# A change to a kernel

A Trainium2 kernel in raw Bass. Each change is traced through the code before it is run; then its result is given, and at the end why.

## The inputs

From the reference program:

~~~python
D_MODEL = 2048
BATCH = 1
SEQ = 256
DEPTH = 1
CHUNK = 64
EPS = 1e-6
ATTN_WIDTH = D_MODEL // 2
HEAD_DIM = 64
N_Q_HEADS = ATTN_WIDTH // HEAD_DIM
N_KV_HEADS = max(1, N_Q_HEADS // 8)
Q_PER_KV = N_Q_HEADS // N_KV_HEADS
WINDOW = 128
WINDOW_CHUNKS = max(1, WINDOW // CHUNK)
KEY_BLOCK = WINDOW_CHUNKS * CHUNK
RET_WIDTH = D_MODEL - ATTN_WIDTH
RET_HEAD_DIM = 256
N_RET_HEADS = RET_WIDTH // RET_HEAD_DIM
D_FF = 4 * D_MODEL
KV_WIDTH = N_KV_HEADS * HEAD_DIM
IN_COLS = ATTN_WIDTH + 2 * KV_WIDTH + 4 * RET_WIDTH
N_MOD = 6
kernel_name = "hybrid_swa_sink_retention_block"
_drawn_inputs = setup_inputs
def setup_inputs(seed: int = 0) -> dict:
    key = jax.random.key(seed)
    ks = jax.random.split(key, 16)
    f32 = jnp.float32
    nrm = lambda k, shape, s: jax.random.normal(k, shape, f32) * s
    return {
        "x": nrm(ks[0], (BATCH, SEQ, D_MODEL), 1.0),
        "c": nrm(ks[1], (BATCH, D_MODEL), 1.0),
        "w_ada": nrm(ks[2], (DEPTH, D_MODEL, N_MOD * D_MODEL), 0.5 * D_MODEL ** -0.5),
        "b_ada": nrm(ks[3], (DEPTH, N_MOD * D_MODEL), 0.01),
        "g_mix": 1.0 + nrm(ks[4], (DEPTH, D_MODEL), 0.02),
        "w_in": nrm(ks[5], (DEPTH, D_MODEL, IN_COLS), D_MODEL ** -0.5),
        "beta_attn": 1.0 + nrm(ks[6], (DEPTH, ATTN_WIDTH), 0.02),
        "sinks": nrm(ks[7], (DEPTH, N_Q_HEADS), 1.0),
        "g_ret": 1.0 + nrm(ks[8], (DEPTH, RET_WIDTH), 0.02),
        "w_out": nrm(ks[9], (DEPTH, D_MODEL, D_MODEL), D_MODEL ** -0.5),
        "g_ffn": 1.0 + nrm(ks[10], (DEPTH, D_MODEL), 0.02),
        "w1": nrm(ks[11], (DEPTH, D_MODEL, D_FF), D_MODEL ** -0.5),
        "w2": nrm(ks[12], (DEPTH, D_FF, D_MODEL), D_FF ** -0.5),
        "g_final": 1.0 + nrm(ks[13], (D_MODEL,), 0.02),
    }
def setup_inputs(seed=0):
    import zlib
    import numpy as np
    out = dict(_drawn_inputs(seed))
    spreads = {}
    factors = {'b_ada': 2.878,
     'g_mix': 5.408,
     'beta_attn': 25.723,
     'sinks': 8.0,
     'g_ret': 38.336,
     'g_ffn': 18.901,
     'g_final': 7.88}
    for name, (base, spread) in spreads.items():
        noise = np.random.default_rng([zlib.crc32(name.encode()), seed]).standard_normal(out[name].shape)
        drawn = base * np.exp(spread * noise) if base else spread * noise
        out[name] = __import__('jax').numpy.asarray(drawn.astype(out[name].dtype))
    for name, factor in factors.items():
        out[name] = (out[name] * factor).astype(out[name].dtype)
    return out
~~~

## The kernel

This version passes the check below. Parts that the changes do not touch are left out, as marked.

~~~python
from contextlib import ExitStack
import numpy as np
import concourse.bass as bass
from concourse import mybir
F32 = mybir.dt.float32
F32R = mybir.dt.float32r
ACT = mybir.ActivationFunctionType
ALU = mybir.AluOpType
AX_X = mybir.AxisListType.X
P = 128
D = 2048
T = 256
TT = T // P
KT = D // P
CHUNK = 64
HEAD = 64
KV_COLS = 128
ATTN = D // 2
RET_HEAD = 256
RET_HEADS = (D - ATTN) // RET_HEAD
PAIRS = ATTN // P
FF = 4 * D
EPS = 1e-6
IN_COLS = ATTN + 2 * KV_COLS + 4 * (D - ATTN)
G = 2048
STAGES = 4
FEAT_COLS = 256
TOK_COLS = 512
STRIPS = D // TOK_COLS
# ... lines 30 to 35 left out
JOBS = [("feat", KV0)]
# ... lines 37 to 42 left out
J_Q, J_QKR, J_GR, J_VR, J_OA, J_OR, J_MLP = 1, 5, 13, 15, 17, 21, 25
N_GROUPS = [4 if kind == "tok" else 2 for kind, _ in JOBS]
FIRST = [sum(N_GROUPS[:j]) for j in range(len(JOBS) + 1)]
SUPER = FF // D
G_MLP = FIRST[J_MLP]
F_JOBS = D // FEAT_COLS
B_GROUPS = 2 * F_JOBS
T_GROUPS = 4
SH1, SC1, GT1, SH2, SC2, GT2 = (n * D for n in range(6))
FIRST_UNITS = [(SC1, 0), (SH1, 1)]
POOL_UNITS = [(GT1, 0), (SH2, 1), (SC2, 1), (GT2, 0)]
PRE = 2 * KT
ADA_WIDE = 40
ADA_BEFORE_MLP = 3 * KT + 2
VEC_PIECES = [(0, 0), (0, 1), (0, 2), (0, 3), (1, 0), (1, 1)]
POOL_PIECES = [(1, 2), (1, 3)]
V_MIX, V_FFN, V_BETA, V_GRET, V_C = 0, 16, 32, 40, 48
def key_count(t):
    return P * (t + 1)
def build(nc, x, c, w_ada, b_ada, g_mix, w_in, beta_attn, sinks, g_ret, w_out, g_ffn, w1, w2,
          g_final, consts, decay_in, out):
    with ExitStack() as ctx:
        base = 16512
        place = {"at": base}
        def region(kib):
            at = place["at"]
            place["at"] += int(kib * 1024)
            return at
        def sb(name, shape, dt, offset):
            return nc.alloc_sbuf_tensor_at(name, shape, dt, offset=offset)
        def sem(name):
            return ctx.enter_context(nc.semaphore(name))
# ... lines 75 to 129 left out
        ps_job = ctx.enter_context(nc.psum_tensor("ps_job", [P, 4, 512], F32))
        ps = ctx.enter_context(nc.psum_tensor("ps", [P, 4, 512], F32))
# ... lines 132 to 145 left out
        h_ready, mod_hi, act_ready = map(sem, ("h_ready", "mod_hi", "act_ready"))
        kv_spread, kv_ready, scaled_keys = map(sem, ("kv_spread", "kv_ready", "scaled_keys"))
        scores_done, logits_ready, exp_done, probs_ready = map(sem, ("scores_done", "logits_ready", "exp_done", "probs_ready"))
        probs_turned, probs_T_ready, pv_done, att_hi, att_ready = map(
            sem, ("probs_turned", "probs_T_ready", "pv_done", "att_hi", "att_ready"))
        qk_done, qk_decayed, gate_exp, ret_done, ret_normed = map(
            sem, ("qk_done", "qk_decayed", "gate_exp", "ret_done", "ret_normed"))
# ... lines 153 to 166 left out
        def group_source(j, q):
            kind, c0 = JOBS[j]
            if kind == "feat":
                return w_in_v[:, 8 * q:8 * q + 8, c0:c0 + FEAT_COLS]
            if kind == "tok":
                return w_in_v[:, 4 * q:4 * q + 4, c0:c0 + TOK_COLS]
            k0 = 4 * q + (PAIRS if kind == "out_ret" else 0)
            return w_out_v[:, k0:k0 + 4, c0:c0 + TOK_COLS]
        def ada_before(g):
            if g <= ADA_WIDE:
                return g
            return min(ADA_BEFORE_MLP, ADA_WIDE + (g - ADA_WIDE) * 2 // 3)
        def pair_at(g, step):
            b, odd = divmod(g - step - FIRST[J_QKR], 2)
            return b if not odd and 0 <= b < PAIRS else None
        ada_slots = [ada[:, 0, :], ada[:, 1, :], x_sb[:, 0, :], x_sb[:, 1, :]]
        def ada_slot(n):
            return n % 4 if n < ADA_WIDE else n % 2
        def ada_fill(n):
            return n // 4 + 1 if n < ADA_WIDE else ADA_WIDE // 4 + (n - ADA_WIDE) // 2 + 1
# ... lines 187 to 194 left out
            def load_group(src, slot, read):
                sp.wait_ge(lo_ready, read)
                sp.dma_start(stage[:, slot, :].rearrange("p (k n) -> p k n", k=src.shape[1]), src).then_inc(stage_full[slot], 16)
# ... lines 198 to 204 left out
            def w1_groups(row, g0):
                for u in range(4):
                    src = w1_v[:, 8 * (u % 2):8 * (u % 2) + 8, bass.ds(row + FEAT_COLS * (u // 2), FEAT_COLS)]
                    g = g0 + u
                    load_group(src, (G_MLP + u) % STAGES, PRE + g - STAGES + 1)
            def w1_block(s, g0):
                with sp.Fori(0, F_JOBS // 2) as m:
                    w1_groups(s * D + m * (2 * FEAT_COLS), g0 + m * 4)
            def w2_block(s, g0):
                with sp.Fori(0, STRIPS) as n:
                    for q in range(T_GROUPS):
                        src = w2_v[:, bass.ds(s * KT + 4 * q, 4), bass.ds(n * TOK_COLS, TOK_COLS)]
                        g = g0 + n * T_GROUPS + q
                        load_group(src, (G_MLP + q) % STAGES, PRE + g - STAGES + 1)
# ... lines 219 to 225 left out
            def store(t, n):
                sp.dma_start(out_v[:, t, n * TOK_COLS:(n + 1) * TOK_COLS], x_sb[:, t, n * TOK_COLS:(n + 1) * TOK_COLS]).then_inc(out_stored, 16)
# ... lines 228 to 237 left out
            def start_sum(col, a):
                nonlocal zeroed
                nc.gpsimd.memset(acc[:, a, :], 0.0).then_inc(acc_zeroed, 1)
                zeroed += 1
                pool.wait_ge(acc_zeroed, zeroed)
                pool.dma_start(acc[0:1, a, :], b_ada[0:1, col:col + D]).then_inc(bias_loaded[a], 16)
                biased[a] += 1
            for col, a in FIRST_UNITS:
                start_sum(col, a)
            nc.gpsimd.memset(ones[:, :], 1.0).then_inc(ones_set, 1)
            def load_tile(n):
                u, k = n // KT, n % KT
                col = POOL_UNITS[u][0]
                pool.dma_start(ada_slots[ada_slot(n)], w_ada[0, k * P:(k + 1) * P, col:col + D]).then_inc(ada_full[ada_slot(n)], 16)
            pool.wait_ge(lo_ready, PRE - STAGES)
            load_tile(0)
            load_tile(1)
            pool.wait_ge(normed, 1)
            load_tile(2)
            load_tile(3)
            for u, (col, a) in enumerate(POOL_UNITS):
                if col == GT2:
                    pool.wait_ge(gate_spread, STRIPS)
                else:
                    pool.wait_ge(mod_summed, u + 1)
                start_sum(col, a)
                pool.wait_ge(bias_loaded[a], 16 * biased[a])
                for k in range(KT):
                    n = u * KT + k
                    pool.wait_ge(ada_scaled, n + 1)
                    nc.gpsimd.tensor_tensor(acc[:, a, :], ada_slots[ada_slot(n)], acc[:, a, :], ALU.add).then_inc(ada_used, 1)
                    pool.wait_ge(ada_used, n + 1)
                    if n < ADA_WIDE - 2:
                        load_tile(n + 4)
                    elif n == ADA_WIDE - 1:
                        pool.dma_start(x_sb[:, :, :], x_v).then_inc(x_reloaded, 16)
                    elif ADA_WIDE <= n < KT * len(POOL_UNITS) - 2:
                        load_tile(n + 2)
                    if n == 3 * KT + 3:
                        pool.wait_ge(squares, 2 + 2 * STRIPS)
                        nc.gpsimd.memset(f_acc[:, :, :], 0.0).then_inc(f_zeroed, 1)
            pool.wait_ge(gfin_loaded, 16)
            for i, (t, n) in enumerate(POOL_PIECES):
                cols = slice(n * TOK_COLS, (n + 1) * TOK_COLS)
                pool.wait_ge(act_scaled, i + 1)
                nc.gpsimd.tensor_tensor(x_sb[:, t, cols], x_sb[:, t, cols], acc[:, 1, cols], ALU.mult).then_inc(pool_out, 1)
        @block.scalar
        def _(act):
            act.dma_start(vec_rows[V_MIX:V_MIX + KT, :], g_mix.rearrange("a (k p) -> (a k) p", p=P)).then_inc(vec_loaded, 16)
            act.dma_start(vec_rows[V_FFN:V_FFN + KT, :], g_ffn.rearrange("a (k p) -> (a k) p", p=P)).then_inc(vec_loaded, 16)
            act.dma_start(vec_rows[V_BETA:V_BETA + 8, :], beta_attn.rearrange("a (k p) -> (a k) p", p=P)).then_inc(vec_loaded, 16)
            act.dma_start(vec_rows[V_GRET:V_GRET + 8, :], g_ret.rearrange("a (k p) -> (a k) p", p=P)).then_inc(vec_loaded, 16)
            act.dma_start(vec_rows[V_C:V_C + KT, :], c.rearrange("a (k p) -> (a k) p", p=P)).then_inc(vec_loaded, 16)
            act.dma_start(cst[:, :], consts).then_inc(cst_loaded, 16)
            act.dma_start(x_sb[:, :, :], x_v).then_inc(x_loaded, 16)
            act.dma_start(sink_row, sinks.to_broadcast([P, 16])).then_inc(sinks_loaded, 16)
            act.wait_ge(x_loaded, 16)
            for t in range(TT):
                nc.scalar.activation(act_hl[:, 4 * t:4 * t + 4, :], x_sb[:, t, :].rearrange("p (k n) -> p k n", k=4), ACT.Square,
                                     accum_out=sq_sum[:, t:t + 1]).then_inc(squares, 1)
            def root(dst, src, n):
                act.wait_ge(var_ready, n)
                nc.scalar.activation(dst, src, ACT.Sqrt).then_inc(std_ready, 1)
            root(std, mean_sq, 1)
            for r in range(8):
                act.wait_ge(turned, r + 1)
                nc.scalar.activation(xn_T[:, 2 * r:2 * r + 2, :], ps[:, r % 4, :].rearrange("p (k n) -> p k n", k=2),
                                     ACT.Copy).then_inc(turned_out, 1)
            def round_group(g, slot, ring, i_fill):
                act.wait_ge(stage_full[slot], 16 * i_fill)
                if not isinstance(g, int) or g >= 2:
                    act.wait_ge(group_used, g - 1)
                nc.scalar.activation(w_hi[:, ring, :], stage[:, slot, :], ACT.Copy).then_inc(hi_ready, 1)
            def static_group(g):
                round_group(g, g % STAGES, g % 2, (PRE + g) // STAGES + 1)
            static_group(0)
            for q in range(4):
                act.wait_ge(h_ready, 4 * q + 4)
                if q == 0:
                    act.wait_ge(squares, 2)
                nc.scalar.activation(act_hl[:, 4 * q:4 * q + 4, 0:T], xn_T[:, 4 * q:4 * q + 4, :], ACT.Copy).then_inc(mod_hi, 1)
            static_group(1)
            def copy_gate(n, spread):
                act.wait_ge(gate_spread, spread)
                if spread > 1:
                    act.wait_ge(x_updated, spread - 1)
                nc.scalar.activation(tmp.rearrange("p a n -> p (a n)"), ps[:, n % 2, :], ACT.Copy).then_inc(gate_copied, 1)
            squared = [TT]
            def row_squares(n, junk):
                act.wait_ge(x_updated, (squared[0] - TT) // TT + 1)
                for t in range(TT):
                    act.wait_ge(squares, squared[0])
                    nc.scalar.activation(junk, x_sb[:, t, n * 512:(n + 1) * 512], ACT.Square,
                                         accum_out=sq_sum[:, 4 * t + n:4 * t + n + 1]).then_inc(squares, 1)
                    squared[0] += 1
            def copy_cross(used, pair):
                act.wait_ge(group_used, used)
                nc.scalar.activation(tmp[:, :, :], ps_job[:, 2 * pair:2 * pair + 2, T:2 * T], ACT.Copy).then_inc(cross_copied, 1)
            def scale_tile(slot, k, fill):
                act.wait_ge(ada_full[slot], 16 * fill)
                nc.scalar.activation(ada_slots[slot], ada_slots[slot], ACT.Copy, scale=vec_T[:, bass.ds(V_C + k, 1)]).then_inc(ada_scaled, 1)
            def exps(b):
                act.wait_ge(logits_ready, b + 1)
                for t in range(TT):
                    nk, at = key_count(t), 256 * t
                    for e in range(2):
                        s = slice(at + e * nk, at + (e + 1) * nk)
                        i = 2 * t + e
                        nc.scalar.activation(probs[b % 2][:, s], probs[b % 2][:, s], ACT.Exp, bias=nmax[:, i:i + 1], accum_out=p_sum[:, i:i + 1]).then_inc(exp_done, 1)
                nc.scalar.activation(p_sink, d_sink, ACT.Exp).then_inc(exp_done, 1)
            def copy_probs_T(b):
                act.wait_ge(probs_turned, b + 1)
                if b:
                    act.wait_ge(pv_done, b)
                nc.scalar.activation(probs_T[:, 256:768], ps[:, 2, :], ACT.Copy).then_inc(probs_T_ready, 1)
                nc.scalar.activation(probs_T[:, 0:256], ps[:, 3, 0:256], ACT.Copy).then_inc(probs_T_ready, 1)
            def attention_head(b):
                act.wait_ge(pv_done, b + 1)
                if b == 0:
                    act.wait_ge(act_ready, 4)
                nc.scalar.activation(attn_hl[:, b, 0:T], ps[:, 3, 256:512], ACT.Copy, scale=vec_T[:, V_BETA + b:V_BETA + b + 1]).then_inc(att_hi, 1)
            def retention_head(h):
                act.wait_ge(ret_turned, h + 1)
                if h == 0:
                    act.wait_ge(group_used, FIRST[J_OA])
                for e in range(2):
                    k = 2 * h + e
                    nc.scalar.activation(act_hl[:, PAIRS + k, 0:T], ps[:, h, e * T:(e + 1) * T], ACT.Copy,
                                         scale=vec_T[:, V_GRET + k:V_GRET + k + 1]).then_inc(ret_hi, 1)
            for j in range(J_MLP):
                for q in range(N_GROUPS[j]):
                    g = FIRST[j] + q
                    if g >= 2:
                        static_group(g)
                    if q == 1 and j >= 1 and JOBS[j - 1][0] == "feat":
                        if j == 2:
                            act.wait_ge(kv_spread, 2)
                        if j >= 2:
                            act.wait_ge(evacuated, j - 1)
                        copy_cross(FIRST[j], (j - 1) % 2)
                    if j == 2 and q == 1:
                        act.wait_ge(kv_spread, 1)
                        nc.scalar.activation(k_dup[:, :, :], ps[:, 0, :].rearrange("p (k n) -> p k n", k=2), ACT.Copy,
                                             scale=float(HEAD) ** -0.5).then_inc(scaled_keys, 1)
                    if pair_at(g, 8) is not None:
                        attention_head(pair_at(g, 8))
                    if pair_at(g, 4) is not None:
                        exps(pair_at(g, 4))
                    if pair_at(g, 7) is not None:
                        copy_probs_T(pair_at(g, 7))
                    if q == 1 and J_GR <= j - 1 < J_VR:
                        n = j - 1 - J_GR
                        act.wait_ge(group_used, FIRST[j])
                        pair = (j - 1) % 2
                        if n == 0:
                            act.wait_ge(scores_done, PAIRS)
                        nc.scalar.activation(gate[:, :, n * 512:(n + 1) * 512], ps_job[:, 2 * pair:2 * pair + 2, :], ACT.Exp,
                                             scale=-1.0).then_inc(gate_exp, 1)
                    if g == FIRST[J_OA] + 4:
                        root(gn_std, gn_var, 2)
                    if g in (FIRST[J_OA] + 6, FIRST[J_OA] + 7):
                        retention_head(2 * (g - FIRST[J_OA] - 6))
                        retention_head(2 * (g - FIRST[J_OA] - 6) + 1)
                    if j > J_OR and q == 1:
                        row_squares(j - 1 - J_OR, v_ret[:, 0, 0:512])
                    if j >= J_OR and q == 1:
                        copy_gate(j - J_OR, j - J_OR + 1)
                    for n in range(ada_before(g - 1) if g else 0, ada_before(g)):
                        scale_tile(ada_slot(n), n % KT, ada_fill(n))
            static_group(G_MLP)
            row_squares(STRIPS - 1, v_ret[:, 0, 0:512])
            root(std, mean_sq, 3)
            static_group(G_MLP + 1)
            act.wait_ge(mod_ready, 4)
            for k in range(KT):
                if k % 2 == 0:
                    act.wait_ge(turned, 8 + k // 2 + 1)
                nc.scalar.activation(h2_T[:, k, :], ps[:, (k // 2) % 4, (k % 2) * T:(k % 2 + 1) * T], ACT.Identity,
                                     bias=shift2[:, k:k + 1], scale=scale2[:, k:k + 1]).then_inc(h_ready, 1)
            def fills(g0, u):
                return (PRE + g0 + u) // STAGES + 1
            def hidden_cross(n, used, pair):
                if isinstance(n, int) and n == 0:
                    act.wait_ge(x_updated, STRIPS)
                else:
                    act.wait_ge(hid_ready, n)
                copy_cross(used, pair)
            def hidden_head(n, k0):
                act.wait_ge(hid_f32, n + 1)
                nc.scalar.activation(hid_hl[:, bass.ds(k0, 2), 0:T], tmp[:, :, :], ACT.Copy).then_inc(hid_hi, 1)
            PB = J_MLP % 2
            def w1_first(n0, g0, fill0, after_w2):
                for u in range(4):
                    if u >= 2 or after_w2:
                        round_group(g0 + u, (G_MLP + u) % STAGES, u % 2, fill0(u))
                    if not after_w2 and u >= 2:
                        scale_tile(u % 2, u, ada_fill(3 * KT + u))
                    if u == 2:
                        hidden_cross(n0, g0 + 2, PB)
                    if u == 3:
                        hidden_head(n0, 0)
            def w1_rest(n0, g0, fill0):
                with act.Fori(0, F_JOBS // 2 - 1) as m:
                    for u in range(4):
                        jj, q = u // 2, u % 2
                        round_group(g0 + 4 + u + m * 4, (G_MLP + u) % STAGES, q, fill0(u) + 1 + m)
                        if q == 0:
                            hidden_cross(n0 + 1 + jj + m * 2, g0 + 4 + 2 * jj + m * 4, (PB + 1 + jj) % 2)
                        else:
                            hidden_head(n0 + 1 + jj + m * 2, m * 4 + 2 + 2 * jj)
            w1_first(0, G_MLP, lambda u: fills(G_MLP, u), False)
            w1_rest(0, G_MLP, lambda u: fills(G_MLP, u))
            def w2_block(g0, fill0, n_last, last, s=None):
                for jj in range(STRIPS):
                    for q in range(T_GROUPS):
                        u = 4 * jj + q
                        round_group(g0 + u, (G_MLP + u) % STAGES, u % 2, fill0(q) + jj)
                        if jj == 0 and q == 0:
                            hidden_cross(n_last, g0, (PB + 1) % 2)
                        if jj == 0 and q == 1:
                            hidden_head(n_last, KT - 2)
                        if not last and q == 1:
                            scale_tile(jj % 2, s * 4 + 4 + jj, s * 2 + ada_fill(3 * KT + 4 + jj))
                        if last and jj > 0 and q == 1:
                            row_squares(jj - 1, act_hl[:, 0, :])
                        if last and q == 2:
                            if jj == 0:
                                act.wait_ge(hid_ready, n_last + 1)
                            copy_gate(jj, STRIPS + jj + 1)
            with act.Fori(0, SUPER - 1) as s:
                g0 = G_MLP + 16 + s * 32
                w2_block(g0, lambda q: (PRE + G_MLP + 16 + q) // STAGES + 1 + s * 8, 7 + s * 8, False, s)
                g1 = G_MLP + 32 + s * 32
                fill1 = lambda u: (PRE + G_MLP + 32 + u) // STAGES + 1 + s * 8
                n1 = 8 + s * 8
                w1_first(n1, g1, fill1, True)
                w1_rest(n1, g1, fill1)
            gl = G_MLP + 16 + 32 * (SUPER - 1)
            w2_block(gl, lambda q: (PRE + gl + q) // STAGES + 1, 8 * SUPER - 1, True)
            row_squares(STRIPS - 1, act_hl[:, 0, :])
            root(std, mean_sq, 4)
            act.wait_ge(normed, 2 + STRIPS)
            for t, n in POOL_PIECES:
                cols = slice(n * TOK_COLS, (n + 1) * TOK_COLS)
                nc.scalar.activation(x_sb[:, t, cols], x_sb[:, t, cols], ACT.Copy, scale=rstd[:, t:t + 1]).then_inc(act_scaled, 1)
        @block.tensor
        def _(pe):
            pe.wait_ge(vec_loaded, 80)
            pe.wait_ge(cst_loaded, 16)
            nc.tensor.transpose(ps[:, 0, 0:64], vec_rows[:, :], ident[0:64, 0:64]).then_inc(vec_turned, 1)
            def turn_normed(src, first):
                for r in range(8):
                    if first and r == 0:
                        pe.wait_ge(vec_ready, 1)
                    if not first and r % 2 == 0:
                        pe.wait_ge(normed, 2 + r // 2)
                    if r >= 4 and first:
                        pe.wait_ge(turned_out, r - 3)
                    elif r >= 4:
                        pe.wait_ge(h_ready, KT + 2 * (r - 4) + 2)
                    for e in range(2):
                        for t in range(TT):
                            k = 2 * r + e
                            last = nc.tensor.transpose(ps[:, r % 4, e * T + t * P:e * T + (t + 1) * P], src[:, t, k * P:(k + 1) * P], ident)
                    last.then_inc(turned, 1)
            pe.wait_ge(normed, 1)
            turn_normed(xn, True)
            def sum_mod(a, bank, col):
                for k in range(KT):
                    last = nc.tensor.matmul(ps[:, bank, col + k:col + k + 1], acc[:, a, k * P:(k + 1) * P], ones[:, 0:1], start=True, stop=True)
                last.then_inc(mod_summed, 1)
            pe.wait_ge(ones_set, 1)
            pe.wait_ge(turned_out, 8)
            pe.wait_ge(lo_ready, PRE - 1)
            sum_mod(0, 0, 0)
            pe.wait_ge(lo_ready, PRE)
            sum_mod(1, 1, 0)
            def feature_group(k0, ring, pair, last_group):
                for k in range(8):
                    kt = k0 + k
                    for e in range(2):
                        o = ps_job[:, 2 * pair + e, :]
                        ws = slice(k * FEAT_COLS + e * P, k * FEAT_COLS + (e + 1) * P)
                        nc.tensor.matmul(o, w_hi[:, ring, ws], act_hl[:, kt, :], start=(kt == 0), stop=False)
                        last = nc.tensor.matmul(o[:, T:2 * T], w_lo[:, ring, ws], act_hl[:, kt, 0:T], start=False,
                                                stop=last_group and k == 7)
                last.then_inc(group_used, 1)
            def token_group(src, k0, ring, pair, first_group, last_group):
                for k in range(4):
                    for t in range(TT):
                        o = ps_job[:, 2 * pair + t, :]
                        a_hi = src[:, k0 + k, t * P:(t + 1) * P]
                        a_lo = src[:, k0 + k, T + t * P:T + (t + 1) * P]
                        wh = w_hi[:, ring, k * TOK_COLS:(k + 1) * TOK_COLS]
                        wl = w_lo[:, ring, k * TOK_COLS:(k + 1) * TOK_COLS]
                        nc.tensor.matmul(o, a_hi, wh, start=first_group and k == 0, stop=False)
                        nc.tensor.matmul(o, a_hi, wl, start=False, stop=False)
                        last = nc.tensor.matmul(o, a_lo, wh, start=False, stop=last_group and k == 3)
                last.then_inc(group_used, 1)
            def spread_kv():
                pe.wait_ge(evacuated, 1)
                for e in range(2):
                    for half in range(2):
                        last = nc.tensor.matmul(ps[half * 64:half * 64 + 64, 0, e * T:(e + 1) * T], ident[:, e * 64:e * 64 + 64],
                                                tmp[:, 0, :], start=True, stop=True, skip_group_check=True)
                last.then_inc(kv_spread, 1)
                for t in range(TT):
                    last = nc.tensor.transpose(ps[:, 1, t * P:(t + 1) * P], tmp[:, 1, t * P:(t + 1) * P], ident)
                last.then_inc(kv_spread, 1)
            def scores(b):
                pe.wait_ge(evacuated, J_Q + b // 2 + 1)
                if b:
                    pe.wait_ge(logits_ready, b)
                if b == 0:
                    pe.wait_ge(scaled_keys, 1)
                    pe.wait_ge(kv_ready, 1)
                for t in range(TT):
                    nk = key_count(t)
                    for e in range(2):
                        last = nc.tensor.matmul(ps[:, e, P * t:P * t + nk], q_T[64 * e:64 * e + 64, b, t * P:(t + 1) * P],
                                                k_dup[64 * e:64 * e + 64, b // 4, 0:nk], start=True, stop=True)
                last.then_inc(scores_done, 1)
            def turn_probs(b):
                pe.wait_ge(probs_ready, b + 1)
                if b:
                    pe.wait_ge(att_ready, b)
                for e in range(2):
                    for m in range(2):
                        s = slice(256 + e * 256 + m * P, 256 + e * 256 + (m + 1) * P)
                        nc.tensor.transpose(ps[:, 2, e * 256 + m * P:e * 256 + (m + 1) * P], probs[b % 2][:, s], ident)
                for e in range(2):
                    last = nc.tensor.transpose(ps[:, 3, e * P:(e + 1) * P], probs[b % 2][:, e * P:(e + 1) * P], ident)
                last.then_inc(probs_turned, 1)
            def probs_values(b):
                pe.wait_ge(probs_T_ready, 2 * b + 2)
                kv = slice(64 * (b // 4), 64 * (b // 4) + 64)
                for e in range(2):
                    o = ps[64 * e:64 * e + 64, 3, 256:512]
                    nc.tensor.matmul(o[:, 0:P], v_att[:, 0, kv], probs_T[:, e * P:(e + 1) * P], start=True, stop=True)
                    for m in range(2):
                        s = slice(256 + e * 256 + m * P, 256 + e * 256 + (m + 1) * P)
                        last = nc.tensor.matmul(o[:, P:2 * P], v_att[:, m, kv], probs_T[:, s], start=(m == 0), stop=(m == 1))
                last.then_inc(pv_done, 1)
            def ret_qk(h):
                for m in range(2):
                    for e in range(2):
                        o = ps[:, h, 0:T] if m == 0 else ps[:, h, T:T + P]
                        last = nc.tensor.matmul(o, qk_ret[:, PAIRS + 2 * h + e, m * P:(m + 1) * P],
                                                qk_ret[:, 2 * h + e, m * P:T], start=(e == 0), stop=(e == 1))
                last.then_inc(qk_done, 1)
            def ret_values(h):
                v = slice(h * RET_HEAD, (h + 1) * RET_HEAD)
                nc.tensor.matmul(ps[:, h, 0:256], decay[:, h, 0:P], v_ret[:, 0, v], start=True, stop=True)
                nc.tensor.matmul(ps[:, h, 256:512], decay[:, h, P:2 * P], v_ret[:, 0, v], start=True, stop=False)
                nc.tensor.matmul(ps[:, h, 256:512], decay[:, h, 2 * P:3 * P], v_ret[:, 1, v], start=False, stop=True).then_inc(ret_done, 1)
            def turn_ret(h):
                pe.wait_ge(ret_normed, h + 1)
                for e in range(2):
                    for t in range(TT):
                        last = nc.tensor.transpose(ps[:, h, e * T + t * P:e * T + (t + 1) * P],
                                                   gate[:, t, (2 * h + e) * P:(2 * h + e + 1) * P], ident)
                last.then_inc(ret_turned, 1)
            def spread_gate(n, bank):
                nc.tensor.matmul(ps[:, bank, :], ones[:, :], acc[:, 0, n * 512:(n + 1) * 512], start=True, stop=True).then_inc(gate_spread, 1)
            for j in range(J_MLP):
                kind = JOBS[j][0]
                for q in range(N_GROUPS[j]):
                    g = FIRST[j] + q
                    pe.wait_ge(lo_ready, PRE + g + 1)
                    if q == 0 and j >= 2:
                        pe.wait_ge(evacuated, j - 1)
                    if j == 0:
                        pe.wait_ge(act_ready, 2 * (q + 1))
                    if j == J_OA and q == 0:
                        pe.wait_ge(att_ready, PAIRS)
                    if j == J_OR:
                        pe.wait_ge(ret_ready, 4 * q + 4)
                    if kind == "feat":
                        feature_group(8 * q, g % 2, j % 2, q == 1)
                    elif kind == "tok":
                        token_group(act_hl, 4 * q, g % 2, j % 2, q == 0, q == 3)
                    elif kind == "out_attn":
                        token_group(attn_hl, 4 * q, g % 2, j % 2, q == 0, q == 1)
                    else:
                        token_group(act_hl, PAIRS + 4 * q, g % 2, j % 2, q == 0, q == 1)
                    if j == 1 and q == 1:
                        spread_kv()
                    if pair_at(g, 6) is not None:
                        probs_values(pair_at(g, 6))
                    if pair_at(g, 4) is not None:
                        turn_probs(pair_at(g, 4))
                    if pair_at(g, 1) is not None:
                        scores(pair_at(g, 1))
                    if j == J_VR and q == 0:
                        pe.wait_ge(att_ready, PAIRS)
                        pe.wait_ge(ada_used, 2 * KT)
                        sum_mod(1, 3, 0)
                    if j == J_VR + 1 and q == 0:
                        pe.wait_ge(mod_ready, 3)
                        for h in range(RET_HEADS):
                            ret_qk(h)
                    if j == J_OA and q == 1:
                        pe.wait_ge(qk_decayed, RET_HEADS)
                        pe.wait_ge(evacuated, J_OA)
                        for h in range(RET_HEADS):
                            ret_values(h)
                    if g in (FIRST[J_OA] + 4, FIRST[J_OA] + 5):
                        turn_ret(2 * (g - FIRST[J_OA] - 4))
                        turn_ret(2 * (g - FIRST[J_OA] - 4) + 1)
                    if j >= J_OR - 1 and j < J_MLP - 1 and q == 1:
                        n = j + 1 - J_OR
                        if n == 0:
                            pe.wait_ge(ret_ready, 2 * RET_HEADS)
                            pe.wait_ge(ada_used, KT)
                        if n >= 2:
                            pe.wait_ge(gate_copied, n - 1)
                        spread_gate(n, n % 2)
                    if j == J_MLP - 1 and q == 0:
                        pe.wait_ge(ada_used, 3 * KT)
                        sum_mod(1, 3, 0)
            pe.wait_ge(mod_ready, 4)
            turn_normed(xn2, False)
            PB = J_MLP % 2
            def w1_two(g, j, first):
                for jj in range(2):
                    for q in range(2):
                        u = 2 * jj + q
                        pe.wait_ge(lo_ready, PRE + 1 + u + g)
                        if q == 0:
                            pe.wait_ge(evacuated, j - 1 + jj)
                        if first and jj == 0:
                            pe.wait_ge(act_ready, 4 + 2 * (q + 1))
                        feature_group(8 * q, u % 2, (PB + jj) % 2, q == 1)
            def w1_block(g0, j0, first):
                if first:
                    w1_two(g0, j0, True)
                    with pe.Fori(1, F_JOBS // 2) as m:
                        w1_two(g0 + m * 4, j0 + m * 2, False)
                else:
                    with pe.Fori(0, F_JOBS // 2) as m:
                        w1_two(g0 + m * 4, j0 + m * 2, False)
            def w2_block(g0, j0, blocks_done, last):
                for jj in range(STRIPS):
                    for q in range(T_GROUPS):
                        pe.wait_ge(lo_ready, PRE + 1 + 4 * jj + q + g0)
                        if q == 0:
                            pe.wait_ge(evacuated, j0 + jj - 1)
                        if jj == 0 and q == 0:
                            pe.wait_ge(hid_ready, blocks_done - 1)
                        if jj == 0 and q == T_GROUPS - 1:
                            pe.wait_ge(hid_ready, blocks_done)
                        token_group(hid_hl, 4 * q, q % 2, (PB + jj) % 2, q == 0, q == T_GROUPS - 1)
                        if last and q == 0:
                            if jj == 0:
                                pe.wait_ge(ada_used, 4 * KT)
                            if jj >= 2:
                                pe.wait_ge(gate_copied, STRIPS + jj - 1)
                            spread_gate(jj, jj % 2)
            w1_block(G_MLP, J_MLP, True)
            with pe.Fori(0, SUPER - 1) as s:
                w2_block(G_MLP + 16 + s * 32, J_MLP + 8 + s * 12, 8 + s * 8, False)
                w1_block(G_MLP + 32 + s * 32, J_MLP + 12 + s * 12, False)
            w2_block(G_MLP + 16 + 32 * (SUPER - 1), J_MLP + 8 + 12 * (SUPER - 1), 8 * SUPER, True)
        @block.vector
        def _(dve):
            steps = [0]
            def link(ins):
                steps[0] += 1
                ins.then_inc(vec_step, 1)
                dve.wait_ge(vec_step, steps[0])
            dve.wait_ge(vec_turned, 1)
            nc.vector.tensor_copy(vec_T, ps[:, 0, 0:64]).then_inc(vec_ready, 1)
            dve.wait_ge(vec_ready, 1)
            def sum_tile(n):
                a, k = n % 2, n // 2
                dve.wait_ge(stage_full[n % STAGES], 16 * (n // STAGES + 1))
                if k:
                    dve.wait_ge(lo_ready, n - 1)
                else:
                    dve.wait_ge(bias_loaded[a], 16)
                nc.vector.scalar_tensor_tensor(out=acc[:, a, :], in0=stage[:, n % STAGES, :], scalar=vec_T[:, V_C + k:V_C + k + 1],
                                               in1=acc[:, a, :], op0=ALU.mult, op1=ALU.add).then_inc(lo_ready, 1)
            def row_norm(total, roots):
                nc.vector.tensor_scalar(mean_sq, total, 1.0 / D, EPS, ALU.mult, ALU.add).then_inc(var_ready, 1)
                dve.wait_ge(std_ready, roots)
                link(nc.vector.reciprocal(rstd, std))
                return refine(rstd, mean_sq, newton[:, 0:2])
            def refine(r, v, step):
                link(nc.vector.tensor_tensor(step, r, r, ALU.mult))
                link(nc.vector.scalar_tensor_tensor(out=step, in0=step, scalar=-0.5, in1=v, op0=ALU.mult, op1=ALU.mult))
                return nc.vector.scalar_tensor_tensor(out=r, in0=step, scalar=1.5, in1=r, op0=ALU.add, op1=ALU.mult)
            for n in range(PRE):
                sum_tile(n)
                if n == 11:
                    dve.wait_ge(squares, 2)
                    link(row_norm(sq_sum[:, 0:2], 1))
                    for t in range(TT):
                        last = nc.vector.tensor_scalar(xn[:, t, :], x_sb[:, t, :], rstd[:, t:t + 1], None, ALU.mult)
                        if t == 0:
                            link(last)
                    last.then_inc(normed, 1)
                if n == 14:
# ... lines 740 to 742 left out
                    for t in range(TT):
                        nc.vector.tensor_copy(s4[:, :, t, :], sink_row.rearrange("p (b e) -> p b e", e=2))
                        link(nc.vector.tensor_scalar(n4[:, :, t, :], sink_row.rearrange("p (b e) -> p b e", e=2), -1.0, None, ALU.mult))
            dve.wait_ge(mod_summed, 1)
            nc.vector.scalar_tensor_tensor(out=scale1, in0=ps[:, 0, 0:KT], scalar=1.0, in1=vec_T[:, V_MIX:V_MIX + KT],
# ... lines 748 to 752 left out
            def modulate(q):
                for k in range(4 * q, 4 * q + 4):
                    nc.vector.tensor_scalar(xn_T[:, k, :], xn_T[:, k, :], scale1[:, k:k + 1], shift1[:, k:k + 1],
                                            ALU.mult, ALU.add).then_inc(h_ready, 1)
            def modulated_tail(source, q, hi):
                dve.wait_ge(mod_hi, hi)
                nc.vector.tensor_tensor(act_hl[:, 4 * q:4 * q + 4, T:2 * T], source[:, 4 * q:4 * q + 4, :],
                                        act_hl[:, 4 * q:4 * q + 4, 0:T].bitcast(F32), ALU.subtract).then_inc(act_ready, 1)
            def split_group(g, slot, ring, n_hi):
                dve.wait_ge(hi_ready, n_hi)
                if not isinstance(g, int) or g >= 2:
                    dve.wait_ge(group_used, g - 1)
                nc.vector.tensor_tensor(w_lo[:, ring, :], stage[:, slot, :], w_hi[:, ring, :].bitcast(F32), ALU.subtract).then_inc(lo_ready, 1)
# ... lines 766 to 775 left out
            def sum_cross(dst, pair, crossed):
                dve.wait_ge(cross_copied, crossed)
                nc.vector.tensor_tensor(dst, ps_job[:, 2 * pair:2 * pair + 2, 0:T], tmp[:, :, :], ALU.add).then_inc(evacuated, 1)
# ... lines 779 to 801 left out
            def normalise(b):
# ... lines 803 to 805 left out
                for t in range(TT):
                    nk, at = key_count(t), 256 * t
                    for e in range(2):
                        i = 2 * t + e
                        s = slice(at + e * nk, at + (e + 1) * nk)
                        last = nc.vector.tensor_scalar(probs[b % 2][:, s], probs[b % 2][:, s], p_inv[:, i:i + 1], None, ALU.mult)
                        if i < 3:
                            steps[0] += 1
                            last.then_inc(vec_step, 1)
                last.then_inc(probs_ready, 1)
            def attention_tail(b):
                dve.wait_ge(att_hi, b + 1)
                nc.vector.scalar_tensor_tensor(out=attn_hl[:, b, T:2 * T], in0=ps[:, 3, 256:512], scalar=vec_T[:, V_BETA + b:V_BETA + b + 1],
                                               in1=attn_hl[:, b, 0:T].bitcast(F32), op0=ALU.mult, op1=ALU.subtract).then_inc(att_ready, 1)
            def silu_gate(n, pair, part):
                cols = gate[:, :, n * 512:(n + 1) * 512]
                if part == 0:
                    dve.wait_ge(gate_exp, n + 1)
                    link(nc.vector.tensor_scalar(cols, cols, 1.0, None, ALU.add))
                if part < 2:
                    link(nc.vector.reciprocal(cols[:, part, :], cols[:, part, :]))
                else:
                    nc.vector.tensor_tensor(cols, ps_job[:, 2 * pair:2 * pair + 2, :], cols, ALU.mult).then_inc(evacuated, 1)
            def group_stats():
# ... lines 830 to 839 left out
                dve.wait_ge(vec_step, steps[0])
                nc.vector.tensor_scalar(gn_var, bn2.rearrange("p (i m) -> p i m", m=2)[:, :, 1], EPS, None, ALU.add).then_inc(var_ready, 1)
            def group_norm(h):
                if h == 0:
# ... lines 844 to 853 left out
                for t in range(TT):
                    i = 2 * h + t
                    s = gate[:, t, h * RET_HEAD:(h + 1) * RET_HEAD]
                    last = nc.vector.tensor_scalar(s, s, gn_rstd[:, i:i + 1], None, ALU.mult)
                    if t == 0:
                        steps[0] += 1
                        last.then_inc(vec_step, 1)
                last.then_inc(ret_normed, 1)
            def retention_tail(h):
                dve.wait_ge(ret_hi, 2 * h + 2)
                for e in range(2):
                    k = 2 * h + e
                    nc.vector.scalar_tensor_tensor(out=act_hl[:, PAIRS + k, T:2 * T], in0=ps[:, h, e * T:(e + 1) * T],
                                                   scalar=vec_T[:, V_GRET + k:V_GRET + k + 1], in1=act_hl[:, PAIRS + k, 0:T].bitcast(F32),
                                                   op0=ALU.mult, op1=ALU.subtract).then_inc(ret_ready, 1)
            def gated_strip(part, n, spread):
                s = slice(n * 512, (n + 1) * 512)
                dve.wait_ge(gate_copied, spread)
                gate_n = tmp.rearrange("p a n -> p (a n)")
                dve.wait_ge(x_reloaded, 16)
                steps[0] += 1
                for t in range(TT):
                    last = nc.vector.tensor_tensor(part[:, t, s], part[:, t, s], gate_n, ALU.mult)
                    if t == 0:
                        last.then_inc(vec_step, 1)
                link(last)
                link(nc.vector.tensor_tensor(x_sb[:, :, s], x_sb[:, :, s], part[:, :, s], ALU.add))
            def add_residual(part, n, j, pair, used):
                s = slice(n * 512, (n + 1) * 512)
                gate_n = tmp.rearrange("p a n -> p (a n)")
                dve.wait_ge(group_used, used)
                steps[0] += 1
                nc.vector.tensor_tensor(part[:, 0, s], ps_job[:, 2 * pair, :], gate_n, ALU.mult).then_inc(vec_step, 1)
                nc.vector.tensor_tensor(part[:, 1, s], ps_job[:, 2 * pair + 1, :], gate_n, ALU.mult).then_inc(evacuated, 1)
                dve.wait_ge(vec_step, steps[0])
                dve.wait_ge(evacuated, j + 1)
                nc.vector.tensor_tensor(x_sb[:, :, s], x_sb[:, :, s], part[:, :, s], ALU.add).then_inc(x_updated, 1)
# ... lines 891 to 912 left out
            for j in range(J_MLP):
                for q in range(N_GROUPS[j]):
                    g = FIRST[j] + q
                    if g >= 2:
                        split_group(g, g % STAGES, g % 2, g + 1)
                    if pair_at(g, 8) is not None:
                        attention_tail(pair_at(g, 8))
                    if pair_at(g, 4) is not None:
                        normalise(pair_at(g, 4))
                    if j >= 1:
                        if J_GR <= j - 1 < J_VR:
# ... lines 924 to 927 left out
                    if j == 2 and q == 1:
                        dve.wait_ge(kv_spread, 2)
                        nc.vector.tensor_copy(v_att[:, :, :], ps[:, 1, 0:256].rearrange("p (t n) -> p t n", t=2)).then_inc(kv_ready, 1)
                    if pair_at(g, 3) is not None:
                        logits(pair_at(g, 3))
                    if j == J_VR and q == 2:
                        dve.wait_ge(mod_summed, 3)
# ... lines 935 to 958 left out
            for n in range(STRIPS):
                cols = slice(n * TOK_COLS, (n + 1) * TOK_COLS)
                nc.vector.tensor_scalar(xn2[:, 0, cols], x_sb[:, 0, cols], rstd[:, 0:1], None, ALU.mult)
                nc.vector.tensor_scalar(xn2[:, 1, cols], x_sb[:, 1, cols], rstd[:, 1:2], None, ALU.mult).then_inc(normed, 1)
            split_group(G_MLP + 1, (G_MLP + 1) % STAGES, 1, G_MLP + 2)
            dve.wait_ge(group_used, G_MLP)
# ... lines 965 to 968 left out
            PB = J_MLP % 2
            def hidden(n, crossed, j_done, pair):
                sum_cross(tmp[:, :, :], pair, crossed)
                dve.wait_ge(evacuated, j_done)
                nc.vector.scalar_tensor_tensor(out=tmp[:, :, :], in0=tmp[:, :, :], scalar=0.0, in1=tmp[:, :, :],
                                               op0=ALU.max, op1=ALU.mult).then_inc(hid_f32, 1)
            def hidden_tail(n, k0):
                dve.wait_ge(hid_hi, n + 1)
                nc.vector.tensor_tensor(hid_hl[:, bass.ds(k0, 2), T:2 * T], tmp[:, :, :], hid_hl[:, bass.ds(k0, 2), 0:T].bitcast(F32),
                                        ALU.subtract).then_inc(hid_ready, 1)
            N_FEAT = J_GR
            def add_strip(jj, used, pair):
                s = slice(jj * 512, (jj + 1) * 512)
                dve.wait_ge(group_used, used)
                dve.wait_ge(f_zeroed, 1)
                nc.vector.tensor_tensor(f_acc[:, :, s], f_acc[:, :, s], ps_job[:, 2 * pair:2 * pair + 2, :], ALU.add).then_inc(evacuated, 1)
            def w1_rest(n0, g0, j0):
                with dve.Fori(0, F_JOBS // 2 - 1) as m:
                    for jj in range(2):
                        for q in range(2):
                            u = 2 * jj + q
                            g = g0 + 4 + u + m * 4
                            split_group(g, (G_MLP + u) % STAGES, u % 2, g + 1)
                            n = n0 + 1 + jj + m * 2
                            if q == 0:
                                hidden(n, N_FEAT + 1 + n, j0 + 2 + jj + m * 2, (PB + 1 + jj) % 2)
                            else:
                                hidden_tail(n, m * 4 + 2 + 2 * jj)
            def w1_first(n0, g0, j0, after_w2):
                for u in range(4):
                    if u >= 2 or after_w2:
                        split_group(g0 + u, (G_MLP + u) % STAGES, u % 2, g0 + u + 1)
                    if u == 0 and after_w2:
                        add_strip(STRIPS - 1, g0, (PB + 1) % 2)
                    if u == 2:
                        hidden(n0, N_FEAT + 1 + n0, j0 + 1, PB)
                    if u == 3:
                        hidden_tail(n0, 0)
# ... lines 1007 to 1040 left out
_INS = ["x", "c", "w_ada", "b_ada", "g_mix", "w_in", "beta_attn", "sinks", "g_ret", "w_out", "g_ffn", "w1", "w2", "g_final"]
def shape_constants():
# ... lines 1043 to 1045 left out
    for t in range(TT):
        q = tok[t * P:(t + 1) * P, None]
        k = tok[None, 0:P * (t + 1)]
        behind = q // CHUNK - k // CHUNK
        keep = (behind >= 0) & (behind <= 1)
        consts[:, P + P * t:P + P * t + P * (t + 1)] = np.where(keep, -np.abs(q - k), -1e34)
    log_g = np.log(1.0 - 2.0 ** (-5.0 - np.arange(RET_HEADS, dtype=np.float64)))
    decay = np.zeros((RET_HEADS, P, 384), np.float32)
    k, q = tok[:, None], tok[None, :]
    for h in range(RET_HEADS):
        full = np.where(k // CHUNK <= q // CHUNK, np.exp(log_g[h] * np.abs(q - k)), 0.0) * RET_HEAD ** -0.5
# ... lines 1057 to 1059 left out
def kernel(**inputs):
    import concourse.bacc as _bacc
    from concourse.bass_utils import run_bass_kernel_spmd as _run
    nc = _bacc.Bacc("TRN2", target_bir_lowering=False, num_devices=1)
    arrays = {f"in_{n}": np.ascontiguousarray(inputs[n]) for n in _INS}
    arrays["in_consts"], arrays["in_decay"] = shape_constants()
    args = [nc.dram_tensor(n, a.shape, mybir.dt.from_np(a.dtype), kind="ExternalInput").ap() for n, a in arrays.items()]
    out = nc.dram_tensor("out_y", (1, T, D), F32, kind="ExternalOutput").ap()
    build(nc, *args, out)
    r = _run(nc, [arrays], core_ids=[0])
    return r.results[0]["out_y"]
~~~

## The check

Each version is built for the chip and then run in the instruction-level simulator with its race detector on. The run must end, and the outputs must be finite and agree with the reference within bounds. A version can fail by a data race, a semaphore race, a deadlock, NaN or inf, wrong values, a read of memory that it has not written, or a refusal by the build. The simulator fills memory that was never written with NaN and refuses most reads of bytes that still belong to an earlier tile.

## Change 1, to the kernel above

~~~diff
--- before.py
+++ after.py
@@ -350,6 +350,8 @@
                 if b:
                     act.wait_ge(pv_done, b)
                 nc.scalar.activation(probs_T[:, 256:768], ps[:, 2, :], ACT.Copy).then_inc(probs_T_ready, 1)
+                if b:
+                    act.wait_ge(att_ready, b)
                 nc.scalar.activation(probs_T[:, 0:256], ps[:, 3, 0:256], ACT.Copy).then_inc(probs_T_ready, 1)
             def attention_head(b):
                 act.wait_ge(pv_done, b + 1)
@@ -560,7 +562,7 @@
             def turn_probs(b):
                 pe.wait_ge(probs_ready, b + 1)
                 if b:
-                    pe.wait_ge(att_ready, b)
+                    pe.wait_ge(probs_T_ready, 2 * b)
                 for e in range(2):
                     for m in range(2):
                         s = slice(256 + e * 256 + m * P, 256 + e * 256 + (m + 1) * P)
@@ -570,6 +572,8 @@
                 last.then_inc(probs_turned, 1)
             def probs_values(b):
                 pe.wait_ge(probs_T_ready, 2 * b + 2)
+                if b:
+                    pe.wait_ge(att_ready, b)
                 kv = slice(64 * (b // 4), 64 * (b // 4) + 64)
                 for e in range(2):
                     o = ps[64 * e:64 * e + 64, 3, 256:512]
~~~

### Trace

1. The hunks, in order.
 - `copy_probs_T` (ACT): for b > 0, a wait `att_ready >= b` before the copy of `ps[:, 3, 0:256]`.
 - `turn_probs` (PE): `att_ready >= b` becomes `probs_T_ready >= 2 * b`, before transposes into `ps` bank 2 and bank 3 columns 0:256.
 - `probs_values` (PE): for b > 0, a wait `att_ready >= b` before matmuls into bank 3 columns 256:512.
 - No shape, buffer or increment changes.

2. Schedule. `N_GROUPS` gives 2 for the first job and for each of the four Q jobs, so `FIRST[J_QKR]` = 10. From `pair_at`:
 - PE runs `turn_probs(b)` at g = 14+2b and `probs_values(b)` at g = 16+2b.
 - ACT runs `copy_probs_T(b)` at 17+2b and `attention_head(b)` at 18+2b.
 - DVE runs `normalise(b)` at 14+2b and `attention_tail(b)` at 18+2b.
 - Within one g, PE issues its group, then `probs_values`, `turn_probs`, `scores`. At g = 16 that is `probs_values(0)`, then `turn_probs(1)`.

3. Hunk 1: can the added ACT wait hang? For b = 1, ACT at g = 19 needs `att_ready >= 1`, from `attention_tail(0)` on DVE at g = 18. That needs `att_hi >= 1` from `attention_head(0)`, earlier on ACT, and `split_group(18)` with `group_used >= 17`, which PE group 16 supplies. PE waits on nothing from ACT g = 19 before that. For b = 7, g = 31 needs `att_ready >= 7`, from DVE g = 30, with the same shape. The wait can always be met. It also keeps ACT's bank 3 read off DVE's tail read.

4. Hunk 3: `probs_values(1)` at g = 18 waits `probs_T_ready >= 4`. The second ACT copy of pair 1 gives count 4, and ACT issues it only after `att_ready >= 1`. The new PE wait is then already met, so there is no cycle. Columns 256:512 are not overwritten before `attention_tail(0)` has read them.

5. Hunk 2, data bytes: `turn_probs(1)` overwrites bank 2 and bank 3 columns 0:256. `probs_T_ready >= 2` means both copies of pair 0 have completed, because each increment sits on its activation. No byte of pair 0 is lost. `probs[b % 2]` is still guarded by `probs_ready`; the body of `logits` is partly left out, but `split_group(13+2b)` before it needs `group_used >= 12+2b`, which follows `turn_probs(b-2)` at PE g = 10+2b.

6. Do the transposes damage the PV accumulation through the written bits? `turn_probs(1)` follows `probs_values(0)` on PE, where matmuls finish in program order. The m = 0, m = 1 group is closed by then, and cleared bits leave data in place. The next group in the bank begins with `start=True`. Values survive.

7. Hunk 2, bank level: who else touches bank 3 while `turn_probs(1)` writes it? `attention_head(0)` reads `ps[:, 3, 256:512]` on ACT after `pv_done >= 1`, and `attention_tail(0)` reads it on DVE after `att_hi >= 1`. The old `att_ready >= 1` put both before `turn_probs(1)`. The Trainium skill's PSUM page says that a TensorE write and a ScalarE or VectorE read in one bank and quadrant collide even at disjoint columns, and that guarding must be by bank.

8. Does another edge still order them? `turn_probs(1)` waits `probs_ready >= 2`, from `normalise(1)` on DVE at g = 16, two groups before `attention_tail(0)`. Its other wait, `probs_T_ready >= 2`, comes from ACT g = 17, before `attention_head(0)` at g = 18. So PE is not held behind either read.

9. The other direction: does ACT's read wait for the transposes? `static_group(18)` needs `group_used >= 17`, satisfied by PE group 16, issued before `probs_values(0)` and `turn_probs(1)`. `act_ready >= 4` is long met. `pv_done >= 1` comes from `probs_values(0)`, again before the transposes. `probs_turned >= 2` is awaited only at ACT g = 19. DVE at g = 18 likewise needs only `hi_ready >= 19`, `group_used >= 17` and `att_hi >= 1`. Nothing closes this direction either.

10. The pattern repeats for a middle pair: `turn_probs(4)` at PE g = 22 against head 3 and tail 3 at g = 24. The last is `turn_probs(7)` at g = 28 against head 6 and tail 6 at g = 30. Pair 7's reads are covered later, since `sum_mod(1, 3, 0)` in J_VR waits `att_ready >= PAIRS`.

11. Weighing: the added waits neither hang nor give a semaphore two meanings, and the bytes stay correct. What remains is an unordered PE write to bank 3 beside ACT and DVE reads of the same bank and partitions, missing on every schedule and first met at pair 1. The forecast is a race report for a PSUM bank conflict; the doubt is only whether disjoint columns of a bank are reported.

Verdict before the run: it fails with a data race (chance of passing: 10 in 100).

### Result

The version failed with a data race.

~~~text
PsumBankConflict: PSUM bank conflict (core 0): Activation READ(ps) and the earlier PE WRITE(ps) both use PSUM bank 7, partitions 0-31, and nothing orders them: the earlier instruction is PE instruction #645 and engine Activation is only synchronized with PE instructions through #639.
Prior Instruction I-2484 :  PE Matmult out=[dt.float32@ps_set+1664:[[2048, 128], [1, 128]]] in=[dt.float32@cst_76_set:[[512, 128], [1, 128]], dt.float32@probs_odd_71_set+128:[[768, 128], [1, 128]]] start_tensor_calc=True stop_tensor_calc=True is_transpose=True tile_size=(128, 128) tile_position=(0, 0)  update:S[probs_turned]++1
Current Instruction I-955 : ACT Activation wait:S[act_ready]>=4 out=[dt.float32r@attn_hl_53_set:[[4096, 128], [1, 256]]] in=[dt.float32@ps_set+1792:[[2048, 128], [1, 256]], 0, dt.float32@small_78_set+32:[[352, 128], [1, 1]], 0] func=ActivationFunctionType.Copy  update:S[att_hi]++1
~~~

## Trying a fix

Steps 7 to 9 found it. PE #645, the `probs_odd` transpose that increments `probs_turned`, writes at 1664, bank 3 of `ps` (bank 7 in the message). Activation, knowing PE only through #639, reads 1792 for `att_hi`. The bank 3 transposes need `att_ready`; the bank 2 ones do not.

~~~diff
--- before.py
+++ after.py
@@ -568,4 +568,6 @@
                         s = slice(256 + e * 256 + m * P, 256 + e * 256 + (m + 1) * P)
                         nc.tensor.transpose(ps[:, 2, e * 256 + m * P:e * 256 + (m + 1) * P], probs[b % 2][:, s], ident)
+                if b:
+                    pe.wait_ge(att_ready, b)
                 for e in range(2):
                     last = nc.tensor.transpose(ps[:, 3, e * P:(e + 1) * P], probs[b % 2][:, e * P:(e + 1) * P], ident)
~~~

`att_ready >= b` puts both reads of pair b-1 before the bank 3 transposes, while bank 2 transposes still start on `probs_T_ready >= 2 * b`. The new wait resembles the passing version's: DVE at g = 18 needs `group_used >= 17` and `att_hi >= 1`, both reachable before PE stops. Increment b + 1 follows `pv_done`, hence this wait, so the count is unambiguous. The remaining risk is an unseen user of bank 2 in omitted lines. Chance of passing: 95 in 100.

The patched version passed the check.

The run confirms that the pair is ordered and that nothing else is reported; the patched version was not run on a chip. The patch cures the fault. It gives up the early start of the bank 3 transposes and of what PE issues after them, and keeps the bank 2 ones free of `att_ready >= b`. The waits added in `copy_probs_T` and `probs_values` are now implied by the one in `turn_probs`; no run tested them alone. The try's doubt about a user of bank 2 rests on left-out lines; the run reported no such fault.

## Why change 1 failed

The rule is in the message and the Trainium skill's PSUM page: two engines' accesses to one bank and quadrant collide even at disjoint columns. Before the change, `att_ready >= b` at the top of `turn_probs` held PE behind the DVE tail, itself behind `att_hi`. By that page, colliding reads mostly return wrong data and the execute ends with status 1004, so a chip is harmed whenever the accesses overlap (not run).

The trace in hindsight. The forecast was right. Steps 7 to 9 decided it, and their orderings hold: same bank at disjoint columns, no edge holding PE back, and none holding ACT back. Only step 7's "guarding must be by bank" is stricter than the page, which asks for bank and quadrant and calls by bank the simple version; here the accesses share quadrants, so nothing changes. The result settles step 11's doubt: disjoint columns of one bank are reported. Step 2's two groups per Q job lean on `JOBS` lines partly left out, and step 5's use of `probs` on the unseen body of `logits`; the message contradicts neither. The DVE tail of steps 7 to 9 is not named in the message; the patched version orders it through `att_ready` before the bank 3 transposes.

To carry over. When a wait before a PE write to PSUM is replaced by one that covers only the overwritten columns, list every ACT and DVE access to any column of that bank in the quadrants that the write touches, and check that each is still ordered with the write in one direction.
